# A change to a kernel

A Trainium2 kernel in raw Bass. Each change is traced through the code before it is run; then its result is given, and at the end why.

## The inputs

From the reference program:

~~~python
D_MODEL = 1024
BATCH = 1
SEQ = 1024
DEPTH = 1
POOL_WIDTH = D_MODEL // 2
POOL_WINDOWS = (2, 4, 8, 16)
POOL_GROUP = POOL_WIDTH // len(POOL_WINDOWS)
LRU_WIDTH = D_MODEL - POOL_WIDTH
LRU_HEADS = 8
LRU_HEAD_DIM = LRU_WIDTH // LRU_HEADS
CONV_WIDTH = 4
LRU_C = 8.0
MIX_WIDTH = POOL_WIDTH + LRU_WIDTH
IN_WIDTH = POOL_WIDTH + 2 * LRU_WIDTH
D_FF = ((8 * D_MODEL // 3 + 255) // 256) * 256
EPS = 1e-6
kernel_name = "hymba_pool_rglru_block"
_drawn_inputs = setup_inputs
def setup_inputs(seed: int = 0) -> dict:
    key = jax.random.key(seed)
    ks = jax.random.split(key, 24)
    f32 = jnp.float32
    def nrm(k, shape, fan_in):
        return jax.random.normal(k, shape, f32) * (fan_in ** -0.5)
    def gain(k, shape):
        return 1.0 + 0.05 * jax.random.normal(k, shape, f32)
    x = jax.random.normal(ks[0], (BATCH, SEQ, D_MODEL), f32)
    ln1_g = gain(ks[1], (DEPTH, D_MODEL))
    w_in = nrm(ks[2], (DEPTH, D_MODEL, IN_WIDTH), D_MODEL)
    pool_w = nrm(ks[3], (DEPTH, len(POOL_WINDOWS), POOL_GROUP, POOL_GROUP), POOL_GROUP)
    pool_scale = 1.0 + 0.1 * jax.random.normal(ks[4], (DEPTH, POOL_WIDTH), f32)
    conv_w = nrm(ks[5], (DEPTH, CONV_WIDTH, LRU_WIDTH), CONV_WIDTH)
    conv_b = 0.02 * jax.random.normal(ks[6], (DEPTH, LRU_WIDTH), f32)
    w_a = nrm(ks[7], (DEPTH, LRU_HEADS, LRU_HEAD_DIM, LRU_HEAD_DIM), LRU_HEAD_DIM)
    b_a = 0.02 * jax.random.normal(ks[8], (DEPTH, LRU_WIDTH), f32)
    w_i = nrm(ks[9], (DEPTH, LRU_HEADS, LRU_HEAD_DIM, LRU_HEAD_DIM), LRU_HEAD_DIM)
    b_i = 0.02 * jax.random.normal(ks[10], (DEPTH, LRU_WIDTH), f32)
    u = jax.random.uniform(ks[11], (DEPTH, LRU_WIDTH), f32, minval=0.9, maxval=0.999)
    s = u ** (1.0 / LRU_C)
    lam = jnp.log(s) - jnp.log1p(-s)
    gn_pool_g = gain(ks[12], (DEPTH, POOL_WIDTH))
    gn_lru_g = gain(ks[13], (DEPTH, LRU_WIDTH))
    w_out = nrm(ks[14], (DEPTH, MIX_WIDTH, D_MODEL), MIX_WIDTH)
    ln2_g = gain(ks[15], (DEPTH, D_MODEL))
    w_ffn_gate = nrm(ks[16], (DEPTH, D_MODEL, D_FF), D_MODEL)
    w_ffn_up = nrm(ks[17], (DEPTH, D_MODEL, D_FF), D_MODEL)
    w_ffn_down = nrm(ks[18], (DEPTH, D_FF, D_MODEL), D_FF)
    lnf_g = gain(ks[19], (D_MODEL,))
    return {"x": x, "ln1_g": ln1_g, "w_in": w_in, "pool_w": pool_w, "pool_scale": pool_scale,
            "conv_w": conv_w, "conv_b": conv_b, "w_a": w_a, "b_a": b_a, "w_i": w_i, "b_i": b_i,
            "lam": lam, "gn_pool_g": gn_pool_g, "gn_lru_g": gn_lru_g, "w_out": w_out,
            "ln2_g": ln2_g, "w_ffn_gate": w_ffn_gate, "w_ffn_up": w_ffn_up,
            "w_ffn_down": w_ffn_down, "lnf_g": lnf_g}
def setup_inputs(seed=0):
    import zlib
    import numpy as np
    out = dict(_drawn_inputs(seed))
    spreads = {}
    factors = {'b_a': 21.86, 'b_i': 8.0}
    for name, (base, spread) in spreads.items():
        noise = np.random.default_rng([zlib.crc32(name.encode()), seed]).standard_normal(out[name].shape)
        drawn = base * np.exp(spread * noise) if base else spread * noise
        out[name] = __import__('jax').numpy.asarray(drawn.astype(out[name].dtype))
    for name, factor in factors.items():
        out[name] = (out[name] * factor).astype(out[name].dtype)
    return out
~~~

## The kernel

This version passes the check below. Parts that the changes do not touch are left out, as marked.

~~~python
from contextlib import ExitStack
import concourse.bass as bass
from concourse import mybir
F32 = mybir.dt.float32
F32R = mybir.dt.float32r
ALU = mybir.AluOpType
AX = mybir.AxisListType
ACT = mybir.ActivationFunctionType
P = 128
KIB = 1024
def hymba_pool_rglru_block(nc, x, ln1_g, w_in, pool_w, pool_scale, conv_w, conv_b, w_a, b_a, w_i, b_i,
                           lam, gn_pool_g, gn_lru_g, w_out, ln2_g, w_gate, w_up, w_down, lnf_g, out):
    S, D = x.shape[1], x.shape[2]
    HALF = S // 2
    TT = S // P
    KT = D // P
    GW = pool_w.shape[1] * pool_w.shape[2]
    GT = GW // P
    TAPS = conv_w.shape[1]
    HD = w_a.shape[2]
    F = w_gate.shape[2]
    FT = F // P
    NP = FT // 2
    KH = KT // 2
# ... lines 25 to 38 left out
    with ExitStack() as ctx:
        BASE = (nc.sbuf_base + 255) // 256 * 256
        ctx.enter_context(nc.sbuf_tensor("arena", [P, 207 * 256], F32))
        def at(name, kib, shape, dt=F32):
            return nc.alloc_sbuf_tensor_at(name, shape, dt, offset=BASE + int(kib * KIB))
        h = at("h", 0, [P, TT, D])
        nT_hi = at("nT_hi", 32, [P, KT, S], F32R)
        nT_lo = at("nT_lo", 64, [P, KT, S], F32R)
# ... lines 47 to 64 left out
        ub = [at(f"ub{s}", 190.25 + 4.125 * s, [P, PAD + S]) for s in range(2)]
        wo_hi = [at("wo_hi0", 120, [P, GT, 512], F32R), at("wo_hi1", 136, [P, GT, 512], F32R), None,
# ... lines 67 to 79 stand in the diff
        xs2 = [at(f"xs2_{s}", 116 - 4 * s, [P, D]) for s in range(2)]
        raw = [at(f"raw{b}", (168.25, 152.25)[b], [P, KH, S]) for b in range(2)]
        T_lo = [at(f"T_lo{b}", (168.25, 152.25)[b], [P, KH, S], F32R) for b in range(2)]
        T_hi23 = at("T_hi23", 120, [P, KH, S], F32R)
        T_hi14 = at("T_hi14", 136, [P, KH, S], F32R)
        T_AT = {"T2": (T_hi23, 0, 1, 1), "T3": (T_hi23, 1, 0, 1), "T1": (T_hi14, 0, 0, 0), "T4": (T_hi14, 1, 1, 0)}
        gu_raw = [at(f"gu_raw{s}", 96 + 8 * s, [P, 2, KT, P]) for s in range(2)]
        RING = 4
        RING_AT = (184.25, 188.25, 192.25, 112)
        r_hi = [at(f"r_hi{s}", RING_AT[s], [P, KH, P], F32R) for s in range(RING)]
# ... lines 90 to 101 stand in the diff
        def part(base, first, tokens):
            return [base + 4 * (first + k) + 2 * tokens for k in range(KH)]
# ... lines 104 to 153 left out
        psum = [ctx.enter_context(nc.psum_tensor(f"bank{b}", [P, 512], F32)) for b in range(8)]
        pj, pg, pt = psum[0:4], psum[4:6], psum[6:8]
        def sem(name):
            return ctx.enter_context(nc.semaphore(name))
# ... lines 158 to 164 left out
        gu_in = [sem(f"gu_in{s}") for s in range(2)]
        gate_1_in = sem("gate_1_in")
        hid_out, hid_a11_out, hid_a12_out = sem("hid_out"), sem("hid_a11_out"), sem("hid_a12_out")
# ... lines 168 to 179 left out
        nlo_a_ok = sem("nlo_a_ok")
        r_lo_ok = sem("r_lo_ok")
        sq_ok = sem("sq_ok")
        sd_ok = sem("sd_ok")
        n_hi_ok = sem("n_hi_ok")
# ... lines 185 to 200 left out
        raw_ok = sem("raw_ok")
        t_hi_ok = sem("t_hi_ok")
        r_hi_ok = sem("r_hi_ok")
        m1_ok = sem("m1_ok")
        silu1_ok, silu2_ok = sem("silu1_ok"), sem("silu2_ok")
# ... lines 206 to 221 left out
        op_evac = sem("op_evac")
        nlo_b_ok = sem("nlo_b_ok")
        t_ok = sem("t_ok")
        t_lo_ok = sem("t_lo_ok")
        wsum_ok = sem("wsum_ok")
        u2_ok, u3_ok, c22_ok, c21_ok, c12_ok = (sem(n) for n in ("u2_ok", "u3_ok", "c22_ok", "c21_ok", "c12_ok"))
        hid1_ok, hid2_ok = sem("hid1_ok"), sem("hid2_ok")
# ... lines 229 to 244 left out
        poolmm_ok = sem("poolmm_ok")
# ... lines 246 to 252 stand in the diff
        VEC, row = {}, 0
# ... lines 254 to 260 left out
        def f32(ap):
            return ap.bitcast(F32)
        def heads(b):
            return slice(b * HD, (b + 1) * HD)
        def cols(c):
            return slice(c * P, (c + 1) * P)
# ... lines 267 to 272 left out
        wo_raw = w_raw[:].rearrange("p s k n -> p (s k n)").rearrange("p (k n) -> p k n", k=GT)
        OUT = [(q, m) for q in range(2) for m in range(TT)] + [(q, m) for m in range(TT) for q in (2, 3)]
        WO_ORDER = (0, 1, 3, 2)
        def y_parts(g, m):
            if g == 0:
# ... lines 278 to 325 stand in the diff
            for at_, name in ((4 + k, "T3"), (7 + k, "T2"), (3 * NP + 4 + k, "T1"), (4 * NP + 1 + k, "T4")):
# ... lines 327 to 338 left out
        D_QUAD = {"M6": (0, 1), "M2": (0, 0), "M7": (1, 1), "M5": (1, 1), "M4": (1, 0), "M3": (0, 1)}
# ... lines 340 to 380 left out
        def _(sp_q):
# ... lines 382 to 442 left out
            def load_gu(f):
                for w, view in enumerate((w_gate_v, w_up_v)):
                    sp_q.dma_start(gu_raw[f % 2][:, w], view[:, :, cols(f)]).then_inc(gu_in[f % 2], 16)
            sp_q.wait_ge(wo_hi_ok, 4)
            sp_q.wait_ge(wo_lo_ok, 4)
# ... lines 448 to 454 stand in the diff
            def store_first(p):
                sp_q.wait_ge(hid1_ok, 2 * p + 2)
                put(p, "A11", hid[0][0][:], hid_a11_out)
                put(p, "A12", hid[1][0][:], hid_a12_out)
            def store_second(p):
                sp_q.wait_ge(hid2_ok, 2 * p + 2)
                put(p, "A22", hid[1][1][:])
                sp_q.wait_ge(hsum_ok, 4 * p + 4)
                put(p, "S1", hsum["S1"][:])
                put(p, "S3", hid[0][1][:])
# ... lines 465 to 471 stand in the diff
                    store_second((f - 3) // 2)
            def load_h(s):
                sp_q.wait_ge(r_lo_ok, entry(FT - 2, "M3") + 1)
                sp_q.wait_ge(hid_a11_out, 16 * (s + 1))
                sp_q.dma_start(h_raw[s][:], hid_ops[s, 0]).then_inc(h_raw_in[s], 16)
            def load_dn(lo, hi):
                for j in range(lo, hi):
                    b, k = DN_ORDER[j]
                    kh, dh = int(b[0]) - 1, int(b[1]) - 1
# ... lines 481 to 524 left out
        def _(pool):
            steps = 0
            def step(ins):
                nonlocal steps
                steps += 1
                ins.then_inc(zeroed, 1)
                pool.wait_ge(zeroed, steps)
# ... lines 532 to 547 left out
            def add_lru_squares(g):
# ... lines 549 to 551 left out
                pool.tensor_tensor(ssum[1][:], ssum[1][:], ssq_next[:], ALU.add).then_inc(ssum_ok, 1)
# ... lines 553 to 561 stand in the diff
                pool.tensor_tensor(lo_of(n)[:], a_block(f, name), f32(hi_of(n)[:]), ALU.subtract)\
                    .then_inc(r_lo_ok, 1)
# ... lines 564 to 571 left out
                    add_lru_squares(3)
# ... lines 573 to 579 stand in the diff
                split_entry(n)
        @block.scalar
        def _(act):
# ... lines 583 to 600 left out
            def nT_hi_part(n):
                for b in range(2):
                    act.wait_ge(xT_ok, 2 * n + b + 1)
                    bank = pt_of(n)[b]
# ... lines 605 to 612 stand in the diff
                src_ = h[:, t, :] if n < TT or n >= 2 * TT else h[:, t, :].rearrange("p (a b) -> p a b", a=KH)
                act.activation(scratch, src_, ACT.Square, accum_out=ssq[:, n:n + 1]).then_inc(sq_ok, 1)
# ... lines 615 to 806 left out
            def hi_entry(n):
# ... lines 808 to 827 stand in the diff
                act.copy(hi_of(n)[:], a_block(f, name)).then_inc(r_hi_ok, 1)
# ... lines 829 to 841 left out
            def first_half_squares(m):
                act.wait_ge(op_evac, 2 * TT + 2 * m + 1)
                if m > 0:
                    act.wait_ge(sq_ok, TT + m)
                act.activation(sq_scr[:], h[:, m, 0:512], ACT.Square, accum_out=ssq_a[:, m:m + 1]).then_inc(sq_half_ok, 1)
            def second_half_squares(m):
                act.wait_ge(op_evac, 2 * TT + 2 * m + 2)
# ... lines 849 to 855 stand in the diff
                    hi_entry(4)
                if m >= 2:
                    nT_hi_part(TT + m - 2)
# ... lines 859 to 861 left out
                if 3 <= m <= 6:
# ... lines 863 to 889 stand in the diff
                act.wait_ge(t_ok, 7 + g if name == "T4" else 3 * g + {"T1": 1, "T3": 2, "T2": 3}[name])
                if tile is T_hi14:
# ... lines 892 to 916 stand in the diff
                    act.wait_ge(r_lo_ok, NE)
# ... lines 918 to 938 left out
            def split_dn(s):
# ... lines 940 to 943 left out
                elif pr in ("M1", "M3"):
                    act.wait_ge(dn_in[D_BLOCK[pr], k], 32 if pr == "M3" else 16)
                else:
                    act.wait_ge(dsum_ok, dsum_count(DSUM_OF[pr], k))
# ... lines 948 to 961 stand in the diff
                        split_h(1)
                    if f == FT - 1 and pr == "M5":
# ... lines 964 to 1044 left out
        def _(dve):
            steps = finished = 0
            def step(ins):
                nonlocal steps
                steps += 1
                ins.then_inc(dve_step, 1)
                dve.wait_ge(dve_step, steps)
# ... lines 1052 to 1234 left out
                dve.tensor_scalar(y[1][:, g, :], y[1][:, g, :], v("gn_lru", g), None, ALU.mult).then_inc(lru_y, 1)
            def split_wo(q):
# ... lines 1237 to 1244 stand in the diff
            def quadrant_matrices():
                for b in range(4):
                    dve.tensor_reduce(add_quads[:, 32 * b:32 * b + 32], ident[:].rearrange("p (q i) -> p i q", q=4),
                                      AX.X, ALU.add)
                for m in range(TT):
                    ins = dve.tensor_reduce(own[:, m], ident[:].rearrange("p (b i) -> p b i", b=4), AX.X, ALU.add)
# ... lines 1251 to 1332 left out
            for n in range(2 * TT):
# ... lines 1334 to 1345 left out
                if n == TT + 3:
# ... lines 1347 to 1364 stand in the diff
                for g in range(2):
                    s1, s2 = t_part(g, 0), t_part(g, 1)
                    dve.tensor_tensor(raw[1][:, :, s1], raw[1][:, :, s1], raw[1][:, :, s2], ALU.subtract)\
                        .then_inc(t_ok, 1)
            def t_lo(name, g):
                tile, j, b, half_ = T_AT[name]
                c = t_part(g, half_)
                dve.wait_ge(t_hi_ok, T_HI.index((name, g)) + 1)
                dve.tensor_tensor(T_lo[b][:, :, c], raw[b][:, :, c], f32(tile[:, :, t_part(g, j)]), ALU.subtract)\
                    .then_inc(t_lo_ok, 1)
            def second_variance(m):
                n = TT + m
                dve.wait_ge(sq_half_ok, m + 1)
                dve.tensor_scalar(var_a[:, m:m + 1], ssq_a[:, m:m + 1], 1.0 / D, EPS, ALU.mult, ALU.add)\
                    .then_inc(var_half_ok, 1)
                dve.wait_ge(var_half_ok, m + 1)
# ... lines 1381 to 1387 stand in the diff
                    norm_rsqrt(NB + 2 + m, TT + m - 1, TT + m)
# ... lines 1389 to 1438 stand in the diff
                dve.wait_ge(hid2_ok, 2 * p + 2)
                if p > 0:
                    dve.wait_ge(hid_out, 16 * 5 * p)
                dve.tensor_tensor(hsum["S1"][:], a21, a22, ALU.add).then_inc(hsum_ok, 1)
                dve.tensor_tensor(a21, a11, a21, ALU.subtract).then_inc(hsum_ok, 1)
                dve.wait_ge(hsum_ok, 4 * p + 1)
                dve.tensor_tensor(hsum["S2"][:], hsum["S1"][:], a11, ALU.subtract).then_inc(hsum_ok, 1)
                dve.wait_ge(hsum_ok, 4 * p + 3)
                dve.tensor_tensor(hsum["S4"][:], a12, hsum["S2"][:], ALU.subtract).then_inc(hsum_ok, 1)
# ... lines 1448 to 1451 left out
            def split_dn(s):
                i, k = s // NP, s % NP
# ... lines 1454 to 1516 stand in the diff
                if name == "T3":
                    dve.wait_ge(dn_in["22", k], 32)
                    dve.tensor_tensor(b12, b22, b12, ALU.subtract).then_inc(dsum_ok, 1)
# ... lines 1520 to 1647 left out
        def _(pe):
# ... lines 1649 to 1665 left out
            def second_transposes(t, ks):
                pe.wait_ge(xs_ok, t - 3)
                for k in ks:
                    if k >= 4 and t == 4:
                        pe.wait_ge(n_lo_ok, x_count(1, k - 3))
                    ins = pe.transpose(xt_bank(1, k)[:, cols(t - 4)], xs[t - 4][:, cols(k)], ident[:])
                    if t == TT - 1:
                        ins.then_inc(xT_ok, 1)
            def transposes(n, xs):
                pe.wait_ge(xs_ok, n - 3)
# ... lines 1676 to 1683 stand in the diff
            def project(c, i, between=()):
# ... lines 1685 to 1794 left out
            def product(bank, pairs, opens, closes):
                n = len(pairs)
                for j, (s_hi, s_lo, m_hi, m_lo) in enumerate(pairs):
                    pe.matmul(bank, s_lo, m_hi, start=(opens and j == 0), stop=False, skip_group_check=True)
                    pe.matmul(bank, s_hi, m_lo, start=False, stop=False, skip_group_check=True)
                    ins = pe.matmul(bank, s_hi, m_hi, start=False, stop=(closes and j == n - 1),
                                    skip_group_check=True)
                return ins
            def b_block(name, k):
                if name[0] == "T":
                    tile, j, b, t = T_AT[name]
                    return tile[:, k, half(j)], T_lo[b][:, k, half(t)]
                kk, t = (int(name[1]) - 1) * KH + k, int(name[2]) - 1
                return nT_hi[:, kk, half(t)], nT_lo[:, kk, half(t)]
            def weight_tile(n, k):
                return hi_of(n)[:, k], lo_of(n)[:, k]
            B_OF = {"M1": "B11", "M6": "T2", "M2": "B21", "M7": "T3", "M5": "T1", "M4": "T4", "M3": "B22"}
# ... lines 1812 to 1878 stand in the diff
            for i, pr in enumerate(PRODUCTS):
                set_ = 4 if CHAIN[pr] == 1 else 0
                for k in range(NP):
# ... lines 1882 to 1886 left out
                    for m in range(4):
                        if k == 0:
                            if pr == "M1":
                                if m == 3:
                                    pe.wait_ge(silu1_ok, FT)
                                else:
# ... lines 1893 to 1901 stand in the diff
                                pe.wait_ge(d_evac, {"M7": 0, "M5": 4, "M4": 8, "M3": 12}[pr] + m + 1)
                        ins = product(psum[set_ + m][:], [down_pair(s, m)], pr in OPENS and k == 0,
                                      pr in ("M2", "M4") and k == NP - 1)
# ... lines 1905 to 1933 left out
~~~

## The check

Each version is built for the chip and then run in the instruction-level simulator with its race detector on. The run must end, and the outputs must be finite and agree with the reference within bounds. A version can fail by a data race, a semaphore race, a deadlock, NaN or inf, wrong values, a read of memory that it has not written, or a refusal by the build. The simulator fills memory that was never written with NaN and refuses most reads of bytes that still belong to an earlier tile.

## Change 1, to the kernel above

~~~diff
--- before.py
+++ after.py
@@ -67,13 +67,14 @@
                  at("wo_hi3", 184.25, [P, GT, 512], F32R)]
         wo_lo = [at("wo_lo0", 128, [P, GT, 512], F32R), at("wo_lo1", 144, [P, GT, 512], F32R)]
         wo_hi[2] = wo_hi[0]
-        wo_lo3 = [at("wo_lo3_0", 192.25, [P, 2, 512], F32R), at("wo_lo3_1", 108, [P, 2, 512], F32R)]
+        wo_lo3 = at("wo_lo3", 192.25, [P, 2, 512], F32R)
+        wo_lo3_end = [at(f"wo_lo3_end{k}", 66 + 8 * k, [P, 512], F32R) for k in range(2)]
         y0_lo = at("y0_lo", 152.25, [P, GT, S], F32R)
         y0_hi = [at(f"y0_hi{m}", (104, 106, 112, 114)[m] if m < 4 else 32 + 2 * m, [P, GT, P], F32R)
                  for m in range(TT)]
         y1_hi = at("y1_hi", 152.25, [P, GT, S], F32R)
         y1_lo = at("y1_lo", 168.25, [P, GT, S], F32R)
-        sq_scr = at("sq_scr", 196.25, [P, 512])
+        sq_scr = at("sq_scr", 34, [P, 512])
         pw_hi, pw_lo = at("pw_hi", 200.5, [P, GT, P], F32R), at("pw_lo", 188.25, [P, GT, P], F32R)
         pd_hi = [at(f"pd_hi{p}", (164.25, 160.25, 164.25, 148.25)[p], [P, S], F32R) for p in range(GT)]
         pd_lo = [at(f"pd_lo{s}", 120 + 4 * s, [P, S], F32R) for s in range(2)]
@@ -90,12 +91,21 @@
         r_lo = [at(f"r_lo{s}", RING_AT[s] + 2, [P, KH, P], F32R) for s in range(RING)]
         e_hi = [at(f"e_hi{n}", 136 + 4 * n, [P, KH, P], F32R) for n in range(4)]
         e_lo = [at(f"e_lo{n}", 138 + 4 * n, [P, KH, P], F32R) for n in range(4)]
-        wsum = {name: at(f"wsum_{name}", 196.25 + 2 * j, [P, KH, P]) for j, name in enumerate(("S1", "S2", "S4"))}
         def blk(j):
             return 34 + 4 * j if j < 4 else 66 + 4 * (j - 4)
-        m1 = at("m1", blk(0), [P, HALF])
-        u2 = at("u2", blk(1), [P, HALF])
-        u3 = at("u3", blk(2), [P, HALF])
+        wsum_rest = {name: at(f"wsum_{name}", 196.25 + 2 * j, [P, KH, P]) for j, name in enumerate(("S1", "S2", "S4"))}
+        wsum_0 = {name: at(f"wsum0_{name}", blk(j), [P, KH, P]) for name, j in (("S1", 5), ("S2", 1), ("S4", 2))}
+        wsum_1 = {"S1": wsum_rest["S1"], "S2": at("wsum1_S2", blk(7), [P, KH, P]), "S4": at("wsum1_S4", blk(3), [P, KH, P])}
+        def wsum(f):
+            return (wsum_0, wsum_1)[f] if f < 2 else wsum_rest
+        m1_1, u2_1, u3_1 = (at(name, blk(j), [P, HALF]) for name, j in (("m1_1", 6), ("u2_1", 7), ("u3_1", 5)))
+        m1_rest, u2_rest, u3_rest = (at(name, blk(j), [P, HALF]) for name, j in (("m1", 0), ("u2", 1), ("u3", 2)))
+        def m1(f):
+            return m1_1 if f == 1 else m1_rest
+        def u2(f):
+            return u2_1 if f == 1 else u2_rest
+        def u3(f):
+            return u3_1 if f == 1 else u3_rest
         hid = [[at("hid00", 116, [P, HALF]), at("hid01", 118, [P, HALF])],
                [at("hid10", blk(3), [P, HALF]), at("hid11", blk(4), [P, HALF])]]
         hsum = {name: at(f"hsum_{name}", blk(5 + j), [P, HALF]) for j, name in enumerate(("S1", "S2", "S4"))}
@@ -246,7 +256,7 @@
         qsum_ok = sem("qsum_ok")
         ss_ok = sem("ss_ok")
         op_ok = sem("op_ok")
-        f0_ok = sem("f0_ok")
+        nlo_c_ok = sem("nlo_c_ok")
         ent_ok = sem("ent_ok")
         step_ok = sem("step_ok")
         tail_ok = sem("tail_ok")
@@ -278,48 +288,51 @@
                 return y0_hi[m][:], y0_lo[:, :, cols(m)]
             return y1_hi[:, :, cols(m)], y1_lo[:, :, cols(m)]
         def wo_low(q, k):
-            return wo_lo3[k // 2][:, k % 2] if q == 3 else wo_lo[q % 2][:, k]
+            if q == 3:
+                return wo_lo3[:, k] if k < 2 else wo_lo3_end[k - 2][:]
+            return wo_lo[q % 2][:, k]
         t2 = t2b[:]
         ig_ring = [sumA[:, PAD:], ig[:]]
         PRODUCTS = ("M1", "M6", "M2", "M7", "M5", "M4", "M3")
         A_OF = {"M1": "A11", "M6": "S2", "M2": "A12", "M7": "S3", "M5": "S1", "M4": "A22", "M3": "S4"}
         CHAIN = {"M1": 0, "M2": 0, "M6": 1, "M7": 1, "M4": 1, "M5": 2, "M3": 2}
         OPENS = ("M1", "M6", "M5")
-        M7_BANK = 7
-        SECOND = ("M1", "M2", "M6", "M7", "M5", "M4", "M3")
-        def products(f):
-            return SECOND if f == 1 else PRODUCTS
+        FIRST = ("M1", "M2", "M3", "M6", "M7", "M5", "M4")
         def entry(f, pr):
-            return 4 + 7 * (f - 1) + products(f).index(pr)
-        NE = 4 + 7 * (FT - 1)
+            return 2 * FIRST.index(pr) + f if f < 2 else 7 * f + PRODUCTS.index(pr)
+        NE = 7 * FT
         def gu_count(f):
             return 32 * (f // 2 + 1) - 16 * (f % 2)
-        ENTRIES = [(0, a) for a in ("A11", "A12", "A21", "A22")] \
-            + [(f, A_OF[pr]) for f in range(1, FT) for pr in products(f)]
+        ENTRIES = [(f, A_OF[pr]) for pr in FIRST for f in range(2)] \
+            + [(f, A_OF[pr]) for f in range(2, FT) for pr in PRODUCTS]
         T_HI = [(t, g) for t in ("T2", "T3", "T1", "T4") for g in range(2)]
         def done(n):
-            return n + 2 if n < 4 else 1 if n == 4 else n + 1
+            return n + 1
         def slot(n):
-            return 2 if n == 4 else (n - 5) % RING
+            return (n - 4) % RING
         def hi_of(n):
             return e_hi[n] if n < 4 else r_hi[slot(n)]
         def lo_of(n):
             return e_lo[n] if n < 4 else r_lo[slot(n)]
         WSUMS = ("S1", "S3", "S2", "S4")
         def wsum_count(f, name):
-            return 4 * (f - 1) + WSUMS.index(name) + 1
+            return 4 * f + WSUMS.index(name) + 1
         def a_block(f, name):
             g = gu_raw[f % 2]
-            if name in wsum:
-                return wsum[name][:]
+            if name in wsum_rest:
+                return wsum(f)[name][:]
             return {"A11": g[:, 0, 0:KH], "A12": g[:, 0, KH:KT], "A21": g[:, 1, 0:KH], "S3": g[:, 1, 0:KH],
                     "A22": g[:, 1, KH:KT]}[name]
         def chain_bank(f, c):
-            return psum[(4 if f == 1 else 3 * (f % 2)) + c]
+            return psum[(4, 2, 6)[c] + f] if f < 2 else psum[3 * (f % 2) + c]
         def product_bank(f, pr):
-            return psum[M7_BANK] if f == 1 and pr in ("M7", "M4") else chain_bank(f, CHAIN[pr])
+            return psum[f] if f < 2 and pr == "M3" else chain_bank(f, CHAIN[pr])
         def opens(f, pr):
-            return pr in OPENS or (f == 1 and pr == "M7")
+            return pr in OPENS or (f < 2 and pr == "M3")
+        def closes(f, pr):
+            return pr in ("M2", "M4", "M3") or (f < 2 and pr == "M5")
+        def norm_hi_count(m, b):
+            return 2 * TT + 2 * m + b + 1 if m < 4 else 2 * TT + 8 + m - 3
         NSTEP = 7 * NP
         DSUM_AT = {}
         for k in range(NP):
@@ -448,7 +461,6 @@
             load_gu(0)
             sp_q.wait_ge(op_ok, 2 * TT)
             sp_q.dma_start(gu_raw[1][:, 0], w_gate_v[:, :, cols(1)]).then_inc(gate_1_in, 16)
-            sp_q.wait_ge(op_ok, 4 * TT)
             sp_q.dma_start(gu_raw[1][:, 1], w_up_v[:, :, cols(1)]).then_inc(gu_in[1], 16)
             def put(p, name, src, done_=hid_out):
                 sp_q.dma_start(hid_ops[p, H_STORE.index(name)], src).then_inc(done_, 16)
@@ -465,7 +477,7 @@
                 put(p, "S2", hsum["S2"][:])
                 put(p, "S4", hsum["S4"][:])
             for f in range(2, FT):
-                sp_q.wait_ge(r_lo_ok, 4 if f == 2 else entry(f - 2, "M3") + 1)
+                sp_q.wait_ge(r_lo_ok, entry(f - 2, "M4" if f < 4 else "M3") + 1)
                 load_gu(f)
                 if f % 2 == 1 and f >= 3:
                     store_first((f - 3) // 2)
@@ -553,9 +565,14 @@
             add_lru_squares(1)
             def nT_lo_a(m):
                 pool.wait_ge(raw_ok, 2 * m + 1)
-                pool.wait_ge(n_hi_ok, 2 * (TT + m) + 1)
+                pool.wait_ge(n_hi_ok, norm_hi_count(m, 0))
                 pool.tensor_tensor(nT_lo[:, 0:KH, cols(m)], raw[0][:, :, cols(m)], f32(nT_hi[:, 0:KH, cols(m)]),
                                    ALU.subtract).then_inc(nlo_a_ok, 1)
+            def nT_lo_c(m):
+                pool.wait_ge(raw_ok, 2 * m + 2)
+                pool.wait_ge(n_hi_ok, norm_hi_count(m, 1))
+                pool.tensor_tensor(nT_lo[:, KH:KT, cols(m)], raw[1][:, :, cols(m)], f32(nT_hi[:, KH:KT, cols(m)]),
+                                   ALU.subtract).then_inc(nlo_c_ok, 1)
             def split_entry(n):
                 pool.wait_ge(r_hi_ok, n + 1)
                 f, name = ENTRIES[n]
@@ -573,7 +590,10 @@
             for m in range(TT):
                 if m == 6:
                     split_entry(4)
-                nT_lo_a(m)
+                if m < 4:
+                    nT_lo_a(m)
+                else:
+                    nT_lo_c(m)
                 if 1 <= m <= 4:
                     split_entry(m - 1)
             for n in range(5, NE):
@@ -605,8 +625,9 @@
                     if n >= TT:
                         act.copy(raw[b][:, :, cols(n % TT)], bank[:].rearrange("p (k n) -> p k n", k=4))\
                             .then_inc(raw_ok, 1)
-                    act.copy(nT_hi[:, 4 * b:4 * b + 4, cols(n % TT)],
-                             bank[:].rearrange("p (k n) -> p k n", k=4)).then_inc(n_hi_ok, 1)
+                    if n - TT < 4 or b == 1:
+                        act.copy(nT_hi[:, 4 * b:4 * b + 4, cols(n % TT)],
+                                 bank[:].rearrange("p (k n) -> p k n", k=4)).then_inc(n_hi_ok, 1)
             def squares(n, t, scratch):
                 if sq_pos(n) > 0:
                     act.wait_ge(sq_ok, sq_pos(n))
@@ -808,20 +829,15 @@
                 f, name = ENTRIES[n]
                 if name in WSUMS:
                     act.wait_ge(wsum_ok, wsum_count(f, name))
-                else:
-                    if f == 1:
-                        act.wait_ge(gate_1_in, 16)
-                    if n > 5:
-                        act.wait_ge(gu_in[f % 2], gu_count(f))
-                    elif f == 0:
-                        act.wait_ge(gu_in[0], gu_count(0))
+                elif f == 1 and name in ("A11", "A12"):
+                    act.wait_ge(gate_1_in, 16)
+                else:
+                    act.wait_ge(gu_in[f % 2], gu_count(f))
                 if n < 4:
                     act.wait_ge(op_ok, 2 * TT)
                 elif n < 7:
                     act.wait_ge(op_ok, 4 * TT)
                 elif n == 7:
-                    act.wait_ge(ent_ok, done(4))
-                elif n == 8:
                     act.wait_ge(xT_ok, 4 * TT)
                 else:
                     act.wait_ge(ent_ok, done(n - 4))
@@ -849,7 +865,7 @@
                 act.wait_ge(sq_half_ok, m + 1)
                 act.activation(sq_scr[:], h[:, m, 512:1024], ACT.Square,
                                accum_out=ssq[:, TT + m:TT + m + 1]).then_inc(sq_ok, 1)
-            for m in range(TT + 2):
+            for m in range(TT + 1):
                 if m < TT:
                     first_half_squares(m)
                 if m == TT:
@@ -863,27 +879,19 @@
                     hi_entry(m - 3)
             def silu1(f):
                 p = f // 2
-                if f == 0:
-                    act.wait_ge(f0_ok, 1)
-                    src_ = psum[0]
-                else:
-                    act.wait_ge(ent_ok, done(entry(f, "M2")))
-                    src_ = chain_bank(f, 0)
+                act.wait_ge(ent_ok, done(entry(f, "M2")))
+                if f == 1:
+                    act.wait_ge(r_lo_ok, entry(1, "M3") + 1)
                 if p > 0 and f % 2 == 0:
                     act.wait_ge(hsum_ok, 4 * (p - 1) + 3)
                     act.wait_ge(hid_a11_out, 16 * p)
                 if p > 0 and f % 2 == 1:
                     act.wait_ge(hsum_ok, 4 * p)
                     act.wait_ge(hid_a12_out, 16 * p)
-                act.activation(hid[f % 2][0][:], src_[:], ACT.Silu).then_inc(silu1_ok, 1)
+                act.activation(hid[f % 2][0][:], chain_bank(f, 0)[:], ACT.Silu).then_inc(silu1_ok, 1)
             def silu2(f):
-                if f == 0:
-                    act.wait_ge(ent_ok, done(1))
-                    src_ = psum[2]
-                else:
-                    act.wait_ge(c12_ok, f)
-                    src_ = hid[f % 2][1]
-                act.activation(hid[f % 2][1][:], src_[:], ACT.Silu).then_inc(silu2_ok, 1)
+                act.wait_ge(c12_ok, f + 1)
+                act.activation(hid[f % 2][1][:], hid[f % 2][1][:], ACT.Silu).then_inc(silu2_ok, 1)
             def t_hi(name, g):
                 tile, j, b, half_ = T_AT[name]
                 c = slice(HALF * half_ + 256 * g, HALF * half_ + 256 * g + 256)
@@ -892,25 +900,38 @@
                     act.wait_ge(ent_ok, done(3))
                 act.copy(tile[:, :, HALF * j + 256 * g:HALF * j + 256 * g + 256], raw[b][:, :, c]).then_inc(t_hi_ok, 1)
             def copy_m1(f):
-                if f >= 2:
-                    act.wait_ge(hid1_ok, f)
-                act.wait_ge(ent_ok, done(2) if f == 1 else done(entry(f, "M1")))
-                act.copy(m1[:], chain_bank(f, 0)[:]).then_inc(m1_ok, 1)
+                if f == 0:
+                    act.wait_ge(sq_ok, 2 * TT)
+                elif f >= 2:
+                    act.wait_ge(hid1_ok, 1 if f == 2 else f)
+                act.wait_ge(ent_ok, done(entry(f, "M1")))
+                act.copy(m1(f)[:], chain_bank(f, 0)[:]).then_inc(m1_ok, 1)
+            copy_m1(0)
+            copy_m1(1)
+            nT_hi_part(2 * TT - 1)
             hi_entry(5)
+            t_hi("T2", 0)
+            hi_entry(6)
             silu1(0)
-            t_hi("T2", 0)
             t_hi("T2", 1)
             t_hi("T3", 0)
             t_hi("T3", 1)
-            hi_entry(6)
-            silu2(0)
-            copy_m1(1)
+            silu1(1)
+            hi_entry(7)
             t_hi("T1", 0)
             t_hi("T1", 1)
-            hi_entry(7)
-            hi_entry(8)
+            for n in range(8, 12):
+                hi_entry(n)
             t_hi("T4", 0)
             t_hi("T4", 1)
+            hi_entry(12)
+            hi_entry(13)
+            hi_entry(14)
+            silu2(0)
+            hi_entry(15)
+            silu2(1)
+            hi_entry(16)
+            hi_entry(17)
             def load_h(s):
                 i, k = s // NP, s % NP
                 if s < STEPS:
@@ -948,14 +969,14 @@
                 if s < STEPS:
                     act.wait_ge(ent_ok, done(entry(FT - 1, "M6")) if s < EARLY else NE)
                 act.copy(d_hi[s % STEPS][:], dn[D_BLOCK[pr], k][:]).then_inc(d_hi_ok, 1)
-            for f in range(1, FT):
-                for pr in products(f):
+            for f in range(2, FT):
+                for pr in PRODUCTS:
                     n = entry(f, pr)
-                    if pr == "M1" and f >= 2:
+                    if pr == "M1":
                         copy_m1(f)
                     if pr == "M2":
                         silu1(f)
-                    if 8 < n + RING < NE:
+                    if n + RING < NE:
                         hi_entry(n + RING)
                     if f == FT - 1 and pr == "M7":
                         split_h(0)
@@ -1237,8 +1258,9 @@
                 dve.wait_ge(wo_hi_ok, WO_ORDER.index(q) + 1)
                 if q == 3:
                     dve.wait_ge(proj_ok, 2 * NC_IN)
-                    dve.tensor_tensor(wo_lo3[0][:], wo_raw[:, 0:2], f32(wo_hi[3][:, 0:2]), ALU.subtract)
-                    dve.tensor_tensor(wo_lo3[1][:], wo_raw[:, 2:4], f32(wo_hi[3][:, 2:4]), ALU.subtract)\
+                    dve.tensor_tensor(wo_lo3[:], wo_raw[:, 0:2], f32(wo_hi[3][:, 0:2]), ALU.subtract)
+                    dve.tensor_tensor(wo_lo3_end[0][:], wo_raw[:, 2], f32(wo_hi[3][:, 2]), ALU.subtract)
+                    dve.tensor_tensor(wo_lo3_end[1][:], wo_raw[:, 3], f32(wo_hi[3][:, 3]), ALU.subtract)\
                         .then_inc(wo_lo_ok, 1)
                 else:
                     dve.tensor_tensor(wo_lo[q % 2][:], wo_raw, f32(wo_hi[q][:]), ALU.subtract).then_inc(wo_lo_ok, 1)
@@ -1347,18 +1369,20 @@
                     split_wo(2)
             def nT_lo_b(m):
                 dve.wait_ge(raw_ok, 2 * m + 2)
-                dve.wait_ge(n_hi_ok, 2 * (TT + m) + 2)
+                dve.wait_ge(n_hi_ok, norm_hi_count(m, 1))
                 dve.tensor_tensor(nT_lo[:, KH:KT, cols(m)], raw[1][:, :, cols(m)], f32(nT_hi[:, KH:KT, cols(m)]),
                                   ALU.subtract).then_inc(nlo_b_ok, 1)
             def t_part(g, half_):
                 return slice(HALF * half_ + 256 * g, HALF * half_ + 256 * g + 256)
             def t_sums(g):
                 s1, s2 = t_part(g, 0), t_part(g, 1)
-                dve.wait_ge(nlo_a_ok, 6 + 2 * g)
-                dve.wait_ge(nlo_b_ok, 6 + 2 * g)
+                dve.wait_ge(raw_ok, 2 * (5 + 2 * g) + 1)
+                dve.wait_ge(nlo_a_ok, 2 * g + 2)
                 dve.tensor_tensor(raw[0][:, :, s1], raw[0][:, :, s2], raw[0][:, :, s1], ALU.subtract).then_inc(t_ok, 1)
                 dve.wait_ge(t_ok, 3 * g + 1)
+                dve.wait_ge(raw_ok, 2 * (5 + 2 * g) + 2)
                 dve.tensor_tensor(raw[0][:, :, s2], raw[1][:, :, s2], raw[0][:, :, s2], ALU.subtract).then_inc(t_ok, 1)
+                dve.wait_ge(nlo_c_ok, 2 * g + 2)
                 dve.tensor_tensor(raw[1][:, :, s2], raw[1][:, :, s2], raw[0][:, :, s1], ALU.subtract).then_inc(t_ok, 1)
             def t4_sums():
                 dve.wait_ge(t_ok, 6)
@@ -1381,7 +1405,26 @@
                 dve.wait_ge(sq_ok, n + 1)
                 dve.tensor_scalar(var[:, n:n + 1], ssq[:, n:n + 1], 1.0 / D, var_a[:, m:m + 1], ALU.mult, ALU.add)\
                     .then_inc(var_ok, 1)
-            for m in range(TT + 2):
+            def weight_sums(f, names):
+                g = gu_raw[f % 2]
+                a11, a12, a21, a22 = g[:, 0, 0:KH], g[:, 0, KH:KT], g[:, 1, 0:KH], g[:, 1, KH:KT]
+                sums = wsum(f)
+                if "S1" in names:
+                    if f == 1:
+                        dve.wait_ge(gate_1_in, 16)
+                    dve.wait_ge(gu_in[f % 2], gu_count(f))
+                    if f >= 2:
+                        dve.wait_ge(r_lo_ok, entry(f - 1, "M5") + 1)
+                    dve.tensor_tensor(sums["S1"][:], a21, a22, ALU.add).then_inc(wsum_ok, 1)
+                    dve.tensor_tensor(a21, a11, a21, ALU.subtract).then_inc(wsum_ok, 1)
+                    dve.wait_ge(wsum_ok, wsum_count(f, "S1"))
+                    dve.tensor_tensor(sums["S2"][:], sums["S1"][:], a11, ALU.subtract).then_inc(wsum_ok, 1)
+                if "S4" in names:
+                    if f >= 2:
+                        dve.wait_ge(r_lo_ok, entry(f - 1, "M3") + 1)
+                    dve.wait_ge(wsum_ok, wsum_count(f, "S2"))
+                    dve.tensor_tensor(sums["S4"][:], a12, sums["S2"][:], ALU.subtract).then_inc(wsum_ok, 1)
+            for m in range(TT + 1):
                 if m < TT:
                     add_projection(2 * TT + 2 * m)
                 if 1 <= m <= TT:
@@ -1389,50 +1432,26 @@
                     normalise(TT + m - 1)
                 if m < TT:
                     add_projection(2 * TT + 2 * m + 1)
-                if m >= 2:
+                if 2 <= m < 6:
                     nT_lo_b(m - 2)
                 if m < TT:
                     second_variance(m)
+                if m in (3, 5):
+                    weight_sums(m // 4, ("S1",))
+                if m in (4, 6):
+                    weight_sums(m // 6, ("S4",))
                 if m == TT:
                     t_sums(0)
-            def weight_sums(f, names):
-                g = gu_raw[f % 2]
-                a11, a12, a21, a22 = g[:, 0, 0:KH], g[:, 0, KH:KT], g[:, 1, 0:KH], g[:, 1, KH:KT]
-                if "S1" in names:
-                    if f == 1:
-                        dve.wait_ge(gate_1_in, 16)
-                    dve.wait_ge(gu_in[f % 2], gu_count(f))
-                    if f >= 2:
-                        dve.wait_ge(r_lo_ok, entry(f - 1, "M5") + 1)
-                    dve.tensor_tensor(wsum["S1"][:], a21, a22, ALU.add).then_inc(wsum_ok, 1)
-                    dve.tensor_tensor(a21, a11, a21, ALU.subtract).then_inc(wsum_ok, 1)
-                    dve.wait_ge(wsum_ok, wsum_count(f, "S1"))
-                    dve.tensor_tensor(wsum["S2"][:], wsum["S1"][:], a11, ALU.subtract).then_inc(wsum_ok, 1)
-                if "S4" in names:
-                    if f >= 2:
-                        dve.wait_ge(r_lo_ok, entry(f - 1, "M3") + 1)
-                    dve.wait_ge(wsum_ok, wsum_count(f, "S2"))
-                    dve.tensor_tensor(wsum["S4"][:], a12, wsum["S2"][:], ALU.subtract).then_inc(wsum_ok, 1)
             def hidden1(f):
                 dve.wait_ge(silu1_ok, f + 1)
-                if f == 0:
-                    dve.wait_ge(f0_ok, 2)
-                    up = psum[1]
-                else:
-                    dve.wait_ge(c21_ok, f)
-                    up = m1
+                dve.wait_ge(c21_ok, f + 1)
                 dst = hid[f % 2][0][:]
-                dve.tensor_tensor(dst, dst, up[:], ALU.mult).then_inc(hid1_ok, 1)
+                dve.tensor_tensor(dst, dst, m1(f)[:], ALU.mult).then_inc(hid1_ok, 1)
             def hidden2(f):
                 dve.wait_ge(silu2_ok, f + 1)
-                if f == 0:
-                    dve.wait_ge(ent_ok, done(3))
-                    up = psum[3]
-                else:
-                    dve.wait_ge(c22_ok, f)
-                    up = u3
+                dve.wait_ge(c22_ok, f + 1)
                 dst = hid[f % 2][1][:]
-                dve.tensor_tensor(dst, dst, up[:], ALU.mult).then_inc(hid2_ok, 1)
+                dve.tensor_tensor(dst, dst, u3(f)[:], ALU.mult).then_inc(hid2_ok, 1)
             def hidden_sums(p):
                 a11, a12, a21, a22 = hid[0][0][:], hid[1][0][:], hid[0][1][:], hid[1][1][:]
                 dve.wait_ge(hid1_ok, 2 * p + 2)
@@ -1454,63 +1473,77 @@
                 dve.wait_ge(d_hi_ok, s + 1)
                 dve.tensor_tensor(d_lo[s % STEPS][:], dn[D_BLOCK[PRODUCTS[i]], k][:], f32(d_hi[s % STEPS][:]),
                                   ALU.subtract).then_inc(d_lo_ok, 1)
-            t_sums(1)
-            hidden1(0)
-            t4_sums()
-            weight_sums(1, ("S1",))
-            for name, g in T_HI[0:4]:
-                t_lo(name, g)
-            hidden2(0)
-            for name, g in T_HI[4:6]:
-                t_lo(name, g)
-            for f in range(1, FT):
-                x_bank, y_bank, z_bank = (chain_bank(f, c) for c in range(3))
-                if f == 1:
-                    for name, g in T_HI[6:]:
-                        t_lo(name, g)
+            def second_sum(f):
                 dve.wait_ge(ent_ok, done(entry(f, "M6")))
-                dve.wait_ge(m1_ok, f)
-                dve.tensor_tensor(u2[:], y_bank[:], m1[:], ALU.add).then_inc(u2_ok, 1)
-                if f == 1:
-                    weight_sums(1, ("S4",))
-                elif f == 2:
-                    hidden_sums(0)
-                    weight_sums(3, ("S1",))
-                elif f + 1 < FT:
-                    weight_sums(f + 1, ("S1",))
+                dve.wait_ge(m1_ok, f + 1)
+                dve.tensor_tensor(u2(f)[:], chain_bank(f, 1)[:], m1(f)[:], ALU.add).then_inc(u2_ok, 1)
+            def third_sum(f):
                 dve.wait_ge(ent_ok, done(entry(f, "M7")))
                 if f == 1:
-                    dve.wait_ge(u2_ok, 1)
-                    dve.tensor_tensor(u3[:], psum[M7_BANK][:], u2[:], ALU.add).then_inc(u3_ok, 1)
-                else:
-                    dve.tensor_tensor(u3[:], y_bank[:], m1[:], ALU.add).then_inc(u3_ok, 1)
+                    dve.wait_ge(r_lo_ok, entry(0, "M5") + 1)
+                dve.tensor_tensor(u3(f)[:], chain_bank(f, 1)[:], m1(f)[:], ALU.add).then_inc(u3_ok, 1)
+            def up_second(f):
                 dve.wait_ge(ent_ok, done(entry(f, "M5")))
-                dve.wait_ge(u3_ok, f)
-                dve.tensor_tensor(u3[:], z_bank[:], u3[:], ALU.add).then_inc(c22_ok, 1)
-                if f == 1:
-                    weight_sums(2, ("S1",))
+                dve.wait_ge(u3_ok, f + 1)
+                dve.tensor_tensor(u3(f)[:], chain_bank(f, 2)[:], u3(f)[:], ALU.add).then_inc(c22_ok, 1)
+            def up_first(f):
+                dve.wait_ge(ent_ok, done(entry(f, "M4")))
+                dve.tensor_tensor(m1(f)[:], chain_bank(f, 1)[:], m1(f)[:], ALU.add).then_inc(c21_ok, 1)
+            def gate_second(f):
+                dst = hid[f % 2][1][:]
+                dve.wait_ge(u2_ok, f + 1)
+                if f < 2:
+                    dve.wait_ge(ent_ok, done(entry(f, "M5")))
+                    step(dve.tensor_tensor(dst, chain_bank(f, 2)[:], u2(f)[:], ALU.add))
+                    dve.tensor_tensor(dst, product_bank(f, "M3")[:], dst, ALU.add).then_inc(c12_ok, 1)
+                else:
+                    dve.wait_ge(ent_ok, done(entry(f, "M3")))
+                    dve.wait_ge(hid_out, 16 * 5 * (f // 2))
+                    dve.tensor_tensor(dst, chain_bank(f, 2)[:], u2(f)[:], ALU.add).then_inc(c12_ok, 1)
+            t_sums(1)
+            t4_sums()
+            for name, g in T_HI[0:6]:
+                t_lo(name, g)
+            second_sum(0)
+            second_sum(1)
+            for name, g in T_HI[6:]:
+                t_lo(name, g)
+            third_sum(0)
+            third_sum(1)
+            up_second(0)
+            gate_second(0)
+            weight_sums(2, ("S1",))
+            up_second(1)
+            gate_second(1)
+            hidden2(0)
+            up_first(0)
+            hidden1(0)
+            weight_sums(2, ("S4",))
+            up_first(1)
+            hidden1(1)
+            hidden2(1)
+            for f in range(2, FT):
+                second_sum(f)
+                if f == 2:
+                    hidden_sums(0)
+                if f + 1 < FT:
+                    weight_sums(f + 1, ("S1",))
+                third_sum(f)
+                up_second(f)
                 if f + 1 < FT:
                     weight_sums(f + 1, ("S4",))
                 else:
                     split_h(0)
                     split_h(1)
-                dve.wait_ge(ent_ok, done(entry(f, "M4")))
-                if f == 1:
-                    dve.tensor_tensor(m1[:], psum[M7_BANK][:], u2[:], ALU.add).then_inc(c21_ok, 1)
-                else:
-                    dve.tensor_tensor(m1[:], y_bank[:], m1[:], ALU.add).then_inc(c21_ok, 1)
+                up_first(f)
                 hidden1(f)
                 if f == FT - 1:
                     split_dn(0)
                     split_dn(1)
-                dve.wait_ge(ent_ok, done(entry(f, "M3")))
-                dve.wait_ge(u2_ok, f)
-                if f >= 2:
-                    dve.wait_ge(hid_out, 16 * 5 * (f // 2))
-                dve.tensor_tensor(hid[f % 2][1][:], z_bank[:], u2[:], ALU.add).then_inc(c12_ok, 1)
+                gate_second(f)
                 if f < FT - 1:
                     hidden2(f)
-                    if f % 2 == 1 and f > 1:
+                    if f % 2 == 1:
                         hidden_sums(f // 2)
             def down_sum(name, k):
                 b11, b12, b21, b22 = (dn[b, k][:] for b in ("11", "12", "21", "22"))
@@ -1676,8 +1709,10 @@
                 for b in range(2):
                     if n == TT:
                         pe.wait_ge(var_ok, NB + 2)
-                    if n > TT:
-                        pe.wait_ge(n_hi_ok, 2 * (n - 1) + b + 1)
+                    if n > TT + 4 and b == 0:
+                        pe.wait_ge(raw_ok, 2 * (n - 1 - TT) + 1)
+                    elif n > TT:
+                        pe.wait_ge(n_hi_ok, norm_hi_count(n - 1 - TT, b))
                     for k in range(4):
                         ins = pe.transpose(pt_of(n)[b][:, cols(k)], xs[n % 2][:, cols(4 * b + k)], ident[:])
                     ins.then_inc(xT_ok, 1)
@@ -1812,67 +1847,61 @@
             def gate_up_product(f, pr):
                 n = entry(f, pr)
                 pe.wait_ge(r_lo_ok, n + 1)
-                if pr == "M1":
-                    if f == 1:
+                if f < 2:
+                    if pr == "M1":
                         pe.wait_ge(pool_y, 2 * GT)
+                        pe.wait_ge(nlo_a_ok, 4)
+                    if pr == "M2":
+                        pe.wait_ge(nlo_b_ok, 4)
+                    if pr == "M3":
+                        pe.wait_ge(op_evac, 4 * TT)
+                        pe.wait_ge(nlo_c_ok, 4)
+                    if pr == "M5":
+                        pe.wait_ge(n_hi_ok, norm_hi_count(TT - 1, 1))
+                    if B_OF[pr][0] == "T":
+                        pe.wait_ge(t_lo_ok, 2 * ("T2", "T3", "T1", "T4").index(B_OF[pr]) + 2)
+                if pr == "M1" and f >= 2:
+                    if f == 2:
+                        pe.wait_ge(c12_ok, 1)
+                    elif f == 3:
+                        pe.wait_ge(c21_ok, 2)
                     else:
                         pe.wait_ge(silu1_ok, f - 1)
-                        if f == 3:
-                            pe.wait_ge(hid2_ok, 1)
                 if pr == "M6" and f >= 2:
                     if f == 2:
-                        pe.wait_ge(hid1_ok, 1)
+                        pe.wait_ge(c12_ok, 2)
+                    elif f == 3:
+                        pe.wait_ge(silu1_ok, 1)
+                    else:
+                        pe.wait_ge(c21_ok, f - 1)
+                if pr == "M5" and f >= 2:
+                    if f == 2:
+                        pe.wait_ge(c21_ok, 1)
                     elif f == 3:
                         pe.wait_ge(silu1_ok, 2)
                     else:
-                        pe.wait_ge(c21_ok, f - 2)
-                if pr == "M5" and f >= 2:
-                    if f == 2:
-                        pe.wait_ge(silu2_ok, 1)
-                    elif f == 3:
-                        pe.wait_ge(c21_ok, 1)
-                    else:
-                        pe.wait_ge(c12_ok, f - 2)
-                if f == 1 and pr in ("M5", "M7"):
-                    pe.wait_ge(n_hi_ok, 4 * TT)
-                if f == 1 and B_OF[pr][0] == "T":
-                    pe.wait_ge(t_lo_ok, 2 * ("T2", "T3", "T1", "T4").index(B_OF[pr]) + 2)
+                        pe.wait_ge(c12_ok, f - 1)
                 if pr == "M2":
-                    pe.wait_ge(m1_ok, f)
-                if pr == "M7" and f >= 2:
-                    pe.wait_ge(u2_ok, f)
+                    pe.wait_ge(m1_ok, f + 1)
+                if pr == "M7":
+                    pe.wait_ge(u2_ok, f + 1)
                 if pr == "M4":
-                    pe.wait_ge(u3_ok, f)
-                if pr == "M3":
-                    pe.wait_ge(c22_ok, f)
+                    pe.wait_ge(u3_ok, f + 1)
+                if pr == "M3" and f >= 2:
+                    pe.wait_ge(c22_ok, f + 1)
                 product(product_bank(f, pr)[:], [(*weight_tile(n, k), *b_block(B_OF[pr], k))
                                                  for k in range(KH)], opens(f, pr),
-                        pr in ("M2", "M4", "M3")).then_inc(ent_ok, 1)
-            for t in range(2):
-                if t == 1:
-                    gate_up_product(1, "M1")
-                pe.wait_ge(op_evac, 4 * TT - 2 + 2 * t)
-                pe.wait_ge(nlo_a_ok, 4 * (t + 1))
-                pe.wait_ge(nlo_b_ok, 4 * (t + 1))
-                for w in range(2):
-                    for kh in range(2):
-                        n = 2 * w + kh
-                        if t == 0:
-                            pe.wait_ge(r_lo_ok, n + 1)
-                            if n == 1:
-                                transposes(2 * TT - 2, xs2)
-                            if n == 3:
-                                transposes(2 * TT - 1, xs2)
-                        ins = product(psum[2 * t + w][:], [(*weight_tile(n, k), *b_block(f"B{kh + 1}{t + 1}", k))
-                                                           for k in range(KH)], kh == 0, kh == 1)
-                        if t == 1:
-                            ins.then_inc(ent_ok, 1)
-                    if t == 0:
-                        ins.then_inc(f0_ok, 1)
-            for f in range(1, FT):
-                for pr in products(f):
-                    if (f, pr) != (1, "M1"):
-                        gate_up_product(f, pr)
+                        closes(f, pr)).then_inc(ent_ok, 1)
+            transposes(2 * TT - 2, xs2)
+            gate_up_product(0, "M1")
+            gate_up_product(1, "M1")
+            transposes(2 * TT - 1, xs2)
+            for pr in FIRST[1:]:
+                for f in range(2):
+                    gate_up_product(f, pr)
+            for f in range(2, FT):
+                for pr in PRODUCTS:
+                    gate_up_product(f, pr)
             def down_pair(s, m):
                 j = s % STEPS
                 return h_hi[j][:, cols(m)], h_lo[j][:, cols(m)], d_hi[j][:], d_lo[j][:]
@@ -1893,9 +1922,9 @@
                                     pe.wait_ge(hid2_ok, FT - 1)
                             if pr == "M6" and m < 2:
                                 if m == 0:
-                                    pe.wait_ge(c21_ok, FT - 1)
+                                    pe.wait_ge(c21_ok, FT)
                                 else:
-                                    pe.wait_ge(c12_ok, FT - 1)
+                                    pe.wait_ge(c12_ok, FT)
                             if pr == "M2":
                                 pe.wait_ge(keep_ok, 3 * (m + 1))
                             if pr in ("M7", "M5", "M4", "M3"):
~~~

### Trace

1. Hunks in order.
- `wo_lo3` keeps 4 KiB at 192.25. Rows 2 and 3 move to `wo_lo3_end` at 66 and 74, and `sq_scr` moves to 34.
- `wsum`, `m1`, `u2` and `u3` become functions of f, with f<2 copies on `blk(j)`. `nlo_c_ok` replaces `f0_ok`.
- Order: `FIRST` interleaves f=0 and f=1. `entry`, `ENTRIES`, `slot`, `done`, `chain_bank`, `product_bank`, `opens` and `closes` change.
- SP: the `op_ok` 4*TT wait goes, and the `load_gu` waits change.
- Pool: `nT_lo_c` takes m>=4.
- ACT: no nT_hi copy for b=0, m>=4, with new `hi_entry`, silu and `copy_m1` orders.
- DVE: sums move into the norm loop, and the f=0,1 chain is rewritten.
- PE: new waits, new order, and down-phase counts of FT.

2. Numbers. TT=8, KH=4, FT=22, NE=154. nT_hi row k lies at 32+4k, with tokens 512 and up at 34+4k; nT_lo is the same from 64. So `blk(0..3)` = 34, 38, 42, 46 and `blk(4..7)` = 66, 70, 74, 78 are exactly the B12 quarter. `B_OF` names B11, B21, B22 and the T's, never B12. Dropping `nT_hi` and `nT_lo` for rows 0:KH, m>=4 removes no operand. The remaining writes (32+4k..34+4k, and rows 4 to 7) miss every blk.

3. Does `wsum0_S4` at 42 (DVE, m=4) destroy `y0_hi[5]` at 32+10=42? OUT runs q=0,1 over all m first, and `wo_lo[q % 2]` with GT rows per q makes q=2,3 the g=1 half, on y1. DVE has passed `add_projection(2*TT)` by then, whose operand is a second-sweep product. PE completes matmuls in order, as the Trainium skill says (TensorE), so the y0 reads are over. `wsum1_S4` over `y0_hi[7]` at 46 closes likewise.

4. Are the blk reuses ordered?
- 70: `wsum0_S1`, then `u3_1`; `third_sum(1)` waits `r_lo_ok` 11, entry (0,M5)=10.
- 78: `wsum1_S2`, then `u2_1`; it waits ent_ok 8, and M6(1) waited r_lo_ok 8.
- 38: `wsum0_S2`, then u2; ent_ok 7.
- 42: `wsum0_S4`, then u3; ent_ok 9, past entry 4.
- 46: `wsum1_S4`, then hid10; `silu1(1)` waits r_lo_ok 6, entry (1,M3)=5.
- 34: `sq_scr`, then m1; `sq_ok` 2*TT.
- 74: `wo_lo3_end[1]`, then `m1_1`; ent_ok 2, with PE past all output products.
- 66: `wo_lo3_end[0]`, then hid11; later still.
- hsum at 70, 74, 78: `hidden_sums(0)` waits hid1_ok 2 and hid2_ok 2, after the last readers.

5. `wo_lo3_end` is written behind `proj_ok` 2*NC_IN, so the first nT_lo is no longer read by the projection. Buffers in lines 47 to 64 that might lie at 66 or 74 are left out. The removed SP wait protected 108..112, where the old `wo_lo3_1` stood; now `y0_hi` at 104..108 precedes `gu_raw[1]`, and op_ok 16 covers it.

6. Counts of n_hi. After 16, m<4 gives two each (24), then one each: m=4 is 25 and m=7 is 28. `norm_hi_count(4,1)` = 24+4-3 = 25, agreeing. `transposes(13)`, b=0, waits raw_ok 9, the m=4 b=0 copy and the only reader of that bank; b=1 waits 25. `transposes(15)` waits 13 and 27. M5 into banks 6 and 7 waits 28, and M3 before it required nlo_c_ok 4, hence raw_ok 16.

7. The raw sums. `t_sums(0)`: raw_ok 11 covers raw[0] of m=5, and nlo_a_ok 2 covers Pool's read of m=0,1. The second op waits raw_ok 12, and the third waits nlo_c_ok 2 for Pool's reads of m=4,5. For g=1 the values are 15, 4, 16, 4. `t4_sums` overwrites raw[1] s1, read last by DVE itself in `nT_lo_b`, in a strict FIFO engine with several waited ops between. It closes.

8. PSUM for f<2: M1/M2 on 4,5; M6/M7/M4 on 2,3; M5 on 6,7; M3 on 0,1.
- M3 waits op_evac 32, before any use of 0..3. M1 waits pool_y 8 for 4,5, whose other earlier users are left out.
- M7 waits u2_ok f+1, M4 waits u3_ok f+1, M2 waits m1_ok f+1, so no bank is read while written.
- Start flags: M3 opens its own bank, M5 closes. `gate_second` adds M5+u2, waits through `step`, then adds M3: one PSUM input each.
- Handover: f=2 needs bank 0 (c12_ok 1), 1 (c12_ok 2), 2 (c21_ok 1). f=3 needs 3 (c21_ok 2), 4 (silu1_ok 1), 5 (silu1_ok 2). f=4 waits silu1 3, c21 3, c12 3, all f=2's.
- The down phase takes bank 4 at c21_ok 22 and 5 at c12_ok 22.

9. Algebra: c22 = M1+M6+M7+M5, c21 = M1+M6+M7+M4, c12 = M1+M6+M5+M3, c11 = M1+M2. These match the general path.

10. Weights. Entries: 0,1 A11; 2,3 A12; 4,5 S4; 6,7 S2; 8,9 S3; 10,11 S1; 12,13 A22. No entry takes A21 raw, so the in-place S3 harms none of them. wsum counts 1..4 (f=0, DVE m=3,4) and 5..8 (m=5,6) match 4f+index+1. `load_gu(2)` waits r_lo_ok 13 and `load_gu(3)` 14, the last readers. gu counts: f=1 16, f=2 64, f=3 48. Ring slots 0..2 (184.25..196.25) wait op_ok 32; slot 3 at 112 waits xT_ok 32, freeing xs2_1; entry 8 waits ent_ok 5.

11. Is there a cycle?
- Pool at m=6 blocks on r_hi_ok 5 before `nT_lo_c(6)`. ACT issues `hi_entry(4)` at m=8, needing wsum_ok 4 and op_ok 32, neither needing Pool's later work.
- ACT then waits ent_ok 1, 2. M1 needs r_lo_ok 2 and nlo_a_ok 4, from Pool m<=3. Next PE does transposes(15), ACT copies it, and nlo_c_ok reaches 4.
- M3(1) needs `hi_entry(5)`, already issued. M6(0) needs hi 6 and T2 lo; `t_hi("T2",1)` sits behind `silu1(0)`, needing only ent_ok 3.
- hi 11 waits ent_ok 8, with T2 only. T4's t_hi follows; DVE reaches `third_sum(0)` after T4 lo, and PE's M7 needs u2_ok, T3, and r_lo_ok 9 and 10.
- hi 14 needs ent_ok 11 and gu_in[0] 64; M5(0) needs T1, and r_lo 13 comes from hi 12, earlier.
- `weight_sums(2)` needs r_lo 12 and the same load. `silu2(0)` needs c12_ok 1, before it on DVE. hi 15 needs wsum 11, which precedes `hidden2(0)`. `silu2(1)` needs c12_ok 2, after M5(1). No cycle.

12. Middle trip, f=2. `copy_m1(2)` waits hid1_ok 1, the f=0 reader of the shared m1; f=3 waits 3. hi 18 onward follow entries 14..17 already issued. `silu1(2)` waits hsum_ok 3, supplied after `second_sum(2)`. `weight_sums(3)` needs r_lo 19, from hi 18 behind ent_ok 15. The silu2 calls of the loop stand in lines left out, so a repeat of `silu2(1)` cannot be excluded there.

13. T tiles: `T_hi14` (136..152) overlays entries 0..3 and waits ent_ok 4, now M1 and M2 of both f. `T_hi23` follows `hi_entry(5)`, past op_ok 32. `hid[0]` at 116..120 overlays xs2_0, read by transposes(14), ahead of M2(0) on PE. It closes.

14. Weighing: no fault found in the printed lines. The riskiest new access is the wsum and u/m reuse of blk slots, closed chiefly by `act.wait_ge(r_lo_ok, entry(1, "M3") + 1)` and `dve.wait_ge(r_lo_ok, entry(0, "M5") + 1)`. The residue is hidden occupants of 34, 66 and 74. The forecast is a pass.

Verdict before the run: it passes the check (chance of passing: 77 in 100).

### Result

The version passed the check. It also gave the right result on a Trainium2 chip.

## Why change 1 passed

A near version read memory that it had not written, or went out of bounds:

~~~text
RuntimeError: Attempt to read data for sbuf tensor raw1_110 (id: 68) accessed memory that's potentially conflicting with
  - T_lo1_112 (line 43, 
~~~

From that version to this one:

~~~diff
--- before.py
+++ after.py
@@ -1502,8 +1502,8 @@
                     dve.tensor_tensor(dst, chain_bank(f, 2)[:], u2(f)[:], ALU.add).then_inc(c12_ok, 1)
             t_sums(1)
+            t4_sums()
             for name, g in T_HI[0:6]:
                 t_lo(name, g)
             second_sum(0)
-            t4_sums()
             second_sum(1)
             for name, g in T_HI[6:]:
~~~

`T_lo[b]` and `raw[b]` are allocated at the same address, 152.25 for b=1. `T_AT` puts T2 at b=1, half 1, so `t_lo` for T2 replaces the `s2` half of `raw[1]` in place with its low part. `t4_sums` still needs that half: it computes `raw[1][:, :, s1]` minus `raw[1][:, :, s2]`.

What keeps this right is `t4_sums()` standing before `for name, g in T_HI[0:6]:`. Both reads of `s2` precede the overwrite in DVE's in-order queue. ACT's earlier readers of T2 are covered by `dve.wait_ge(t_hi_ok, ...)` inside `t_lo`. The later T4 copies wait for `t_ok` 7 and 8.

The near version differs only in calling `t4_sums()` after `second_sum(0)`, hence after T2's `t_lo`. Its message names a read of `raw1_110` conflicting with `T_lo1_112`, which is exactly this pair. The `t_hi_ok` wait orders ACT's copy only and does not preserve the value for DVE's later subtraction. The rule comes from the message and the code's shared offsets. On a chip the near version would likely subtract a rounding remainder and give a wrong T4; not run.

The trace in hindsight. The forecast was right, but no step tested the pair that the near run exposes. Step 7 came closest: it checked `t4_sums` against the earlier `nT_lo_b` reads and stopped there. Step 13 treated `T_hi14` and `T_hi23` but left out `T_lo[1]` lying on `raw[1]`. Step 14 ranked the `blk` slots as riskiest and so missed this overlay. Steps 5 and 8 rested partly on left-out allocations and bank users, step 12 on left-out silu2 calls. The pass settles those doubts for the simulator, and the chip gave the right result too.

To carry over. When a change reorders steps around an in-place split such as `t_lo`, list every later reader of the raw half that it overwrites, readers on the same engine included, and check, besides the waits, that each is issued before the split.
